# A change to a kernel

A Trainium2 kernel in raw Bass. Each change is traced through the code before it is run; then its result is given, and at the end why.

## The inputs

From the reference program:

~~~python
D_MODEL = 2048
BATCH = 1
SEQ = 256
DEPTH = 1
CTX_LEN = 256
GRID_W = 64
MLA_HEADS = 8
QK_NOPE_DIM = 128
QK_ROPE_DIM = 64
V_HEAD_DIM = 128
Q_LORA_RANK = 512
KV_LORA_RANK = 256
MLA_WIDTH = MLA_HEADS * V_HEAD_DIM
ATTN_SCALE = (QK_NOPE_DIM + QK_ROPE_DIM) ** -0.5
ROPE_BASE = 10000.0
Q_BLOCK = 128
CONV_WIDTH = D_MODEL - MLA_WIDTH
CONV_K = 3
Q_END = Q_LORA_RANK
KV_END = Q_END + KV_LORA_RANK
KR_END = KV_END + QK_ROPE_DIM
IN_COLS = KR_END + 3 * CONV_WIDTH
N_EXPERTS = 32
N_EXPERT_GROUPS = 4
TOPK_GROUPS = 2
TOP_K = 4
EXPERT_FF = 256
SHARED_FF = 512
ROUTED_SCALE = 2.5
N_MOD = 6
NORM_EPS = 1e-6
kernel_name = "hybrid_mla_shortconv_moe_dit_block"
_drawn_inputs = setup_inputs
def setup_inputs(seed: int = 0) -> dict:
    key = jax.random.key(seed)
    ks = jax.random.split(key, 26)
    f32 = jnp.float32
    def nrm(k, shape, s):
        return jax.random.normal(k, shape, f32) * s
    def gain(k, shape):
        return 1.0 + 0.02 * jax.random.normal(k, shape, f32)
    d = D_MODEL
    return {
        "x": nrm(ks[0], (BATCH, SEQ, d), 1.0),
        "c": nrm(ks[1], (BATCH, d), 1.0),
        "ctx": nrm(ks[2], (BATCH, CTX_LEN, d), 1.0),
        "c_ctx": nrm(ks[3], (d,), 1.0),
        "w_mod": nrm(ks[4], (DEPTH, d, N_MOD * d), 0.5 * d ** -0.5),
        "b_mod": nrm(ks[5], (DEPTH, N_MOD * d), 0.02),
        "attn_norm": gain(ks[6], (DEPTH, d)),
        "w_in": nrm(ks[7], (DEPTH, d, IN_COLS), d ** -0.5),
        "q_a_norm": gain(ks[8], (DEPTH, Q_LORA_RANK)),
        "w_q_b": nrm(ks[9], (DEPTH, Q_LORA_RANK, MLA_HEADS * (QK_NOPE_DIM + QK_ROPE_DIM)), Q_LORA_RANK ** -0.5),
        "kv_a_norm": gain(ks[10], (DEPTH, KV_LORA_RANK)),
        "w_kv_b": nrm(ks[11], (DEPTH, KV_LORA_RANK, MLA_HEADS * (QK_NOPE_DIM + V_HEAD_DIM)), KV_LORA_RANK ** -0.5),
        "conv_w": nrm(ks[12], (DEPTH, CONV_K, CONV_WIDTH), CONV_K ** -0.5),
        "o_norm_mla": gain(ks[13], (DEPTH, MLA_WIDTH)),
        "o_norm_conv": gain(ks[14], (DEPTH, CONV_WIDTH)),
        "w_out": nrm(ks[15], (DEPTH, d, d), d ** -0.5),
        "ffn_norm": gain(ks[16], (DEPTH, d)),
        "w_router": nrm(ks[17], (DEPTH, d, N_EXPERTS), d ** -0.5),
        "router_bias": nrm(ks[18], (DEPTH, N_EXPERTS), 0.01),
        "w_exp_gate": nrm(ks[19], (DEPTH, N_EXPERTS, d, EXPERT_FF), d ** -0.5),
        "w_exp_up": nrm(ks[20], (DEPTH, N_EXPERTS, d, EXPERT_FF), d ** -0.5),
        "w_exp_down": nrm(ks[21], (DEPTH, N_EXPERTS, EXPERT_FF, d), EXPERT_FF ** -0.5),
        "w_sh_gate": nrm(ks[22], (DEPTH, d, SHARED_FF), d ** -0.5),
        "w_sh_up": nrm(ks[23], (DEPTH, d, SHARED_FF), d ** -0.5),
        "w_sh_down": nrm(ks[24], (DEPTH, SHARED_FF, d), SHARED_FF ** -0.5),
        "final_norm": gain(ks[25], (d,)),
    }
def setup_inputs(seed=0):
    import zlib
    import numpy as np
    out = dict(_drawn_inputs(seed))
    spreads = {}
    factors = {'attn_norm': 3.251,
     'q_a_norm': 7.341,
     'o_norm_mla': 3.425,
     'o_norm_conv': 3.056,
     'final_norm': 2.717}
    for name, (base, spread) in spreads.items():
        noise = np.random.default_rng([zlib.crc32(name.encode()), seed]).standard_normal(out[name].shape)
        drawn = base * np.exp(spread * noise) if base else spread * noise
        out[name] = __import__('jax').numpy.asarray(drawn.astype(out[name].dtype))
    for name, factor in factors.items():
        out[name] = (out[name] * factor).astype(out[name].dtype)
    return out
~~~

## The kernel

This version passes the check below. Parts that the changes do not touch are left out, as marked.

~~~python
from contextlib import ExitStack
import numpy as np
import concourse.bass as bass
from concourse import mybir
from concourse.alu_op_type import AluOpType as ALU
ACT = mybir.ActivationFunctionType
AX = mybir.AxisListType
F32 = mybir.dt.float32
BF16 = mybir.dt.bfloat16
I32 = mybir.dt.int32
P = 128
D = 2048
T = 256
KC = D // P
HEADS, NOPE, ROPE, VD = 8, 128, 64, 128
QL, KVL = 512, 256
CW = D - HEADS * VD
KR0 = QL + KVL
CONV0 = KR0 + ROPE
NE, NG, FF = 32, 4, 256
EPS = 1e-6
SCALE = float(NOPE + ROPE) ** -0.5
GRID_W = 64
ROUTED_SCALE = 2.5
TOP_K = 4
SLOTS = 64
PASSES = T // SLOTS
BIG = 1e30
C_ID, C_ONE, C_ROTQ, C_DUP, C_ROTK = 0, 128, 256, 384, 512
C_COS, C_SIN, C_SEL2, C_SUM4, C_TRI, C_IOTA, C_LOW, C_HALF = 640, 896, 1152, 1160, 1192, 1320, 1384, 1400
NCONST = 1401
V_AN, V_QN, V_KN, V_CW, V_OM, V_OC, V_FN = 0, 16, 20, 22, 46, 54, 62
NVEC = 78
# ... lines 34 to 61 left out
def block_kernel(nc, x, c, ctx_in, c_ctx, w_mod, b_mod, attn_norm, w_in, q_a_norm, w_q_b, kv_a_norm, w_kv_b,
                 conv_w, o_norm_mla, o_norm_conv, w_out, ffn_norm, w_router, router_bias,
                 w_exp_gate, w_exp_up, w_exp_down, w_sh_gate, w_sh_up, w_sh_down, final_norm, consts, out):
    with ExitStack() as stack:
        def sb(name, shape, dt=F32):
            return stack.enter_context(nc.sbuf_tensor(name, shape, dt))
        def sem(name):
            return stack.enter_context(nc.semaphore(name))
# ... lines 70 to 77 left out
        modT = sb("modT", [P, 96, 2])
# ... lines 79 to 90 left out
        amul2 = sb("amul2", [P, KC])
# ... lines 92 to 102 left out
        more = sb("more", [P, NE // 2], I32)
# ... lines 104 to 115 left out
        down = [slot[4 + u].rearrange("p (k n) -> p k n", k=2) for u in range(2)]
# ... lines 117 to 143 left out
        xg = nreg[:, 0:2048].rearrange("p (c s) -> p c s", c=KC)
# ... lines 145 to 150 left out
        before, iota = cst[:, C_TRI:C_TRI + P], cst[:, C_IOTA:C_IOTA + SLOTS]
        low = cst[:, C_LOW:C_LOW + NG * NG].rearrange("p (a b) -> p a b", a=NG)
        ps = stack.enter_context(nc.psum_tensor("ps", [P, 8, 512], F32))
# ... lines 154 to 181 left out
                                                  sem("hT_dve"))
        split_act, split_ready = sem("split_act"), sem("split_ready")
        rt_rows, rt_copied, rt_full, rt_sig, mask_ready, rank_full, rank_ready = (
            sem("rt_rows"), sem("rt_copied"), sem("rt_full"), sem("rt_sig"), sem("mask_ready"), sem("rank_full"),
            sem("rank_ready"))
        sh_gate, sh_up, sh_silu, sh_act, sh_down = (sem("sh_gate"), sem("sh_up"), sem("sh_silu"), sem("sh_act"),
                                                          sem("sh_down"))
        gu_in = [sem(f"gu_in{q}") for q in range(4)]
        gu_used = [sem(f"gu_used{q}") for q in range(4)]
        down_in, down_used = sem("down_in"), [sem(f"down_used{u}") for u in range(2)]
        pick_ready, pickw_ready, gx_full, gx_act, gx_dve, pickT_full, pickT_out = (
            sem("pick_ready"), sem("pickw_ready"), sem("gx_full"), sem("gx_act"), sem("gx_dve"), sem("pickT_full"),
            sem("pickT_out"))
        gu_full, silu_done, act_ready, actT_full, actT_out, dn_full, ye_out, sc_full, y_add = (
            sem("gu_full"), sem("silu_done"), sem("act_ready"), sem("actT_full"), sem("actT_out"), sem("dn_full"),
            sem("ye_out"), sem("sc_full"), sem("y_add"))
        mean_sq, root, mean_wide, root_wide = sem("mean_sq"), sem("root"), sem("mean_wide"), sem("root_wide")
        fin_h, fin_sq, fin_done, stored = sem("fin_h"), sem("fin_sq"), sem("fin_done"), sem("stored")
        v_step = sem("v_step")
# ... lines 201 to 206 left out
        wu = w_exp_up[0].rearrange("e (c p) n -> p e c n", p=P)
        wd = w_exp_down[0].rearrange("e (c p) n -> p e c n", p=P)
        sg = w_sh_gate[0].rearrange("(c p) n -> p c n", p=P)
        su = w_sh_up[0].rearrange("(c p) n -> p c n", p=P)
        sd = w_sh_down[0].rearrange("(c p) n -> p c n", p=P)
        def k_of(s, k):
            return slot[s].rearrange("p (k n) -> p k n", k=k)
        FIRST = 0
        MOD_SLOTS = [0, 1, 2, 5]
        W_OUT = [(n, half) for n in range(4) for half in (1, 0)]
        USES = 10
        WO_USE = [(j % 3, USES + j // 3 + 1) for j in range(len(W_OUT))]
        SH_USE = [14, 14, 13, 1, 1, 5]
        block = stack.enter_context(nc.Block())
        @block.sync
        def _(sp):
# ... lines 223 to 231 left out
            def load_mod(g, u):
                for half in range(2):
                    s = MOD_SLOTS[2 * u + half]
                    sp.dma_start(k_of(s, 8), wm[:, 8 * half:8 * half + 8, bass.ds(g * 512, 512)])\
                      .then_inc(w_full[s], 16)
# ... lines 237 to 250 left out
            def load_group(i, u):
                for q in range(4):
                    if q == 3:
                        sp.wait_ge(mod_rows, 4 * i + u + 8)
                    elif not (i is FIRST and u == 0):
                        sp.wait_ge(m_used[q], 4 * i + u)
                    sp.dma_start(mslot[q], wm[:, 4 * q:4 * q + 4, bass.ds((4 * i + u + 8) * 512, 512)])\
                      .then_inc(m_full[q], 16)
            def load_conv(i, s, col):
                sp.dma_start(k_of(s, KC), wi[:, :, bass.ds(col + i * 256, 256)]).then_inc(w_full[s], 16)
            sp.wait_ge(q_full, 2)
            load_conv(0, 0, CONV0 + CW)
# ... lines 263 to 289 left out
            sp.dma_start(wr[:, :, :], w_router[0].rearrange("(c p) n -> p c n", p=P)).then_inc(router_in, 16)
            sp.dma_start(rb[:, :], router_bias.to_broadcast([P, NE])).then_inc(router_in, 16)
            for j, ((n, half), (s, use)) in enumerate(zip(W_OUT, WO_USE)):
                if j < 3:
# ... lines 294 to 308 left out
            sp.wait_ge(split_ready, 2)
            sp.dma_start(k_of(3, KC), su[:, :, FF:2 * FF]).then_inc(w_full[3], 16)
            def load_quarter(i, q):
                for u in range(2):
                    for g, src in ((0, wg), (1, wu)):
                        sp.dma_start(gu[:, q, u, g, :, :].rearrange("p k n -> p (k n)").rearrange("p (k n) -> p k n", k=4),
                                     src[:, bass.ds(2 * i + u, 1), 4 * q:4 * q + 4, :]
                                     .rearrange("p a c n -> p (a c) n")).then_inc(gu_in[q], 16)
            def load_down(i):
                for u in range(2):
                    if i is not FIRST:
                        sp.wait_ge(down_used[u], i)
                    sp.dma_start(down[u], wd[:, bass.ds(2 * i + u, 1), :, :].rearrange("p a c n -> p (a c) n"))\
                      .then_inc(down_in, 16)
            sp.wait_ge(sh_gate, 2)
            load_quarter(0, 0)
            sp.wait_ge(sh_up, 2)
            load_quarter(0, 1)
            sp.wait_ge(sh_gate, 4)
            load_quarter(0, 2)
            sp.wait_ge(sh_up, 4)
            load_quarter(0, 3)
            sp.wait_ge(sh_down, 16)
            load_down(FIRST)
            with sp.Fori(1, NE // 2) as i:
                for q in range(4):
                    sp.wait_ge(gu_used[q], i)
                    load_quarter(i, q)
                load_down(i)
            sp.wait_ge(gu_used[0], NE // 2)
            sp.dma_start(gainB, final_norm.rearrange("(a d) -> a d", a=1).to_broadcast([P, D])).then_inc(gain_in, 16)
            for t in range(2):
# ... lines 341 to 344 left out
        def _(pool):
            nc.gpsimd.memset(csT[:, :, :], 0.0).then_inc(zeroed, 1)
            nc.gpsimd.memset(upad[:, :, :], 0.0).then_inc(zeroed, 1)
            roots = [0]
            def power(v):
                roots[0] += 1
                pool.wait_ge(mean_sq, roots[0])
                nc.gpsimd.tensor_tensor(v, v, cst[:, C_HALF:C_HALF + 1].to_broadcast(list(v.shape)), ALU.pow)\
                    .then_inc(root, 1)
            power(tiny[:, 8:12])
            pool.wait_ge(mods_ready, 1)
            for m in range(8):
                if m >= 2:
                    pool.wait_ge(diag_used, m - 1)
                for j in range(4):
                    at = (2 if m < 4 else 5) * KC + 4 * (m % 4) + j
                    ins = nc.gpsimd.tensor_scalar(diag[:, m % 2, 128 * j:128 * j + 128], ident, modT[:, at, 0:1],
                                                  None, ALU.mult)
                ins.then_inc(diag_ready, 1)
            for at in (10, 11, 14, 15):
                power(stat[:, at:at + 1])
        @block.tensor
        def _(pe):
            def mm(o, l, r, start, stop):
                return nc.tensor.matmul(o, l, r, start=start, stop=stop)
# ... lines 370 to 374 left out
            def mod_cols_of(n, b):
                pe.wait_ge(part_full, n + 1)
                if n is not FIRST:
                    pe.wait_ge(modT_done, n)
                for j in range(4):
                    ins = mm(ps[:, 5, 8 * b + 2 * j:8 * b + 2 * j + 2], part[:, b, 128 * j:128 * j + 128], sel2,
                             True, True)
                ins.then_inc(mod_cols, 1)
            def first_groups(i, first):
                for u in range(2):
                    if not first:
# ... lines 386 to 440 left out
            mm(ps[:, 2, :], cst[:, C_DUP:C_DUP + P], krs[:, :], True, True)
            mm(ps[:, 3, 0:T], cst[:, C_ROTK:C_ROTK + P], krs[:, 0:T], True, True).then_inc(kr_mm, 1)
            pe.wait_ge(mean_wide, 2)
            pe.wait_ge(kr_done, 1)
            pe.wait_ge(kv_out, 2)
            def conv_blocks(i, s, first_bank):
                pe.wait_ge(w_full[s], 16 * i + 16 * 6)
                w = k_of(s, KC)
                for m in range(2):
                    for k in range(KC):
                        ins = mm(ps[:, first_bank + m, 0:T], w[:, k, 128 * m:128 * m + 128], nT[:, k, 0:T],
                                 k == 0, k == KC - 1)
                    ins.then_inc(conv_full, 1)
            def group_rows(i, u):
                for k in range(KC):
                    q = k // 4
                    if k % 4 == 0:
                        pe.wait_ge(m_full[q], 16 * (4 * i + u) + 16)
                    ins = mm(ps[32 * (k % 4):32 * (k % 4) + 32, 6 + u % 2, :], csT[:, k, :], mslot[q][:, k % 4, :],
                             k < 4, k >= 12)
                    if k % 4 == 3:
                        ins.then_inc(m_used[q] if q < 3 else mod_rows, 1)
# ... lines 463 to 479 left out
            def project(j, width, steps):
                if j >= 4:
                    pe.wait_ge(proj_dve if j % 2 else proj_act, (j - 4) // 2 + 1)
                for n, (ls, r) in enumerate(steps):
                    for u, l in enumerate(ls):
                        rows_ = slice(P // len(ls) * u, P // len(ls) * (u + 1))
                        ins = mm(ps[rows_, j % 4, 0:width], l, r, n == 0, n == len(steps) - 1)
                ins.then_inc(proj_full, 1)
            def rotate(p):
                pe.wait_ge(proj_act, 3 * (p // 2) + p % 2 + 1)
                if p >= 2:
                    pe.wait_ge(qr_ready, p - 1)
                mm(ps[:, 6 + p % 2, 0:T], cst[:, C_ROTQ:C_ROTQ + P], qraw[:, p % 2, :], True, True).then_inc(rot_full, 1)
            pe.wait_ge(q_ready, 1)
            for s in range(2):
# ... lines 495 to 517 left out
            for m in range(8):
                pe.wait_ge(diag_ready, m + 1)
                if m >= 2:
                    pe.wait_ge(gate_done, m - 1)
                mm(ps[:, 6 + m % 2, :], ones, diag[:, m % 2, :], True, True).then_inc(diag_used, 1)
            pe.wait_ge(proj_act, 14)
            pe.wait_ge(proj_dve, 14)
            def scores(n):
                h, t = n // 2, n % 2
                r = 64 * (h % 2)
                if n >= 2:
                    pe.wait_ge(exp_done, n - 1)
                mm(ps[:, n % 2, :], qnT[:, h, 128 * t:128 * t + 128], knT[:, h, :], True, False)
                mm(ps[:, n % 2, :], qrT[r:r + 64, h // 2, 128 * t:128 * t + 128], krT[r:r + 64, :], False, True)\
                    .then_inc(score_full, 1)
            def head_square(h):
                if h == 0:
                    pe.wait_ge(gate_done, 8)
                pe.wait_ge(msq, h + 1)
                mm(ps[:, 7, 0:T], ones, sqr[:, h % 4, :], h == 0, h == 7).then_inc(msq_used, 1)
# ... lines 538 to 594 left out
            for t in range(2):
                ins = mm(ps[:, 5, 32 * t:32 * t + 32], part[:, 0, 128 * t:128 * t + 128], sum4, True, True)
            ins.then_inc(rt_full, 1)
            for u in range(2):
# ... lines 599 to 608 left out
                if u == 0:
                    pe.wait_ge(mask_ready, 1)
                    mm(ps[:, 5, 0:32], before, mask[:, 0, :], True, True)
                    mm(ps[:, 5, 32:64], ones, mask[:, 0, :], True, False)
                    mm(ps[:, 5, 32:64], before, mask[:, 1, :], False, True)
                    mm(ps[:, 5, 64:96], ones, mask[:, 0, :], True, False)
                    mm(ps[:, 5, 64:96], ones, mask[:, 1, :], False, True).then_inc(rank_full, 1)
                    pe.wait_ge(rank_ready, 1)
                w = k_of(4 + u, 2)
                pe.wait_ge(w_full[4 + u], 16 * SH_USE[4 + u])
                pe.wait_ge(sh_act, 2 * u + 2)
                for j in range(8):
                    t, m = j // 4, j % 4
                    if 8 * u + j >= 4:
                        pe.wait_ge(y_add, 8 * u + j - 3)
                    for k in range(2):
                        ins = mm(ps[:, 4 + m, :], shT[:, k, 128 * t:128 * t + 128], w[:, k, 512 * m:512 * m + 512],
                                 k == 0, k == 1)
                    ins.then_inc(sh_down, 1)
            def pair_pass(i, t, last):
                pe.wait_ge(pick_ready, t + 1)
                for b in range(4):
                    if b >= 2:
                        pe.wait_ge((gx_act, gx_dve)[b % 2], 2 * t + 1)
                    for j in range(4):
                        k = 4 * b + j
                        for n in range(6):
                            ins = mm(ps[:, b % 2, 128 * j:128 * j + 128], parts[n % 3][:, n // 3, 128 * k:128 * k + 128],
                                     pick[:, n // 3, :], n == 0, n == 5)
                    ins.then_inc(gx_full, 1)
                pe.wait_ge(pickw_ready, t + 1)
                for j in range(2):
                    ins = nc.tensor.transpose(ps[:, 3, 128 * j:128 * j + 128], pickw[:, j, :], ident)
                ins.then_inc(pickT_full, 1)
                for q in range(4):
                    pe.wait_ge(gu_in[q], 64 * i + 64)
                    pe.wait_ge((gx_act, gx_dve)[q % 2], 2 * t + (q // 2 + 1))
                    for k in range(4):
                        for u in range(2):
                            ins = mm(ps[64 * u:64 * u + 64, 2, :], xg[:, 4 * q + k, 64 * u:64 * u + 64],
                                     gu[:, q, u, :, k, :], q == 0 and k == 0, q == 3 and k == 3)
                    if q == 3:
                        ins.then_inc(gu_full, 1)
                    elif last:
                        ins.then_inc(gu_used[q], 1)
                pe.wait_ge(act_ready, t + 1)
                for k in range(2):
                    ins = nc.tensor.transpose(ps[:, 3, 256 + 128 * k:384 + 128 * k], act[:, 1, 128 * k:128 * k + 128], ident)
                    if k == 0 and last:
                        ins.then_inc(gu_used[3], 1)
                ins.then_inc(actT_full, 1)
                pe.wait_ge(down_in, 32 * i + 32)
                pe.wait_ge(actT_out, t + 1)
                def scatter(n):
                    pe.wait_ge(ye_out, 4 * t + (n + 1))
                    for h in range(2):
                        m = 2 * n + h
                        pe.wait_ge(y_add, 8 * t + (16 + max(m - 1, 0)))
                        ins = mm(ps[:, 6 + h, :], pickT[:, 128 * h:128 * h + 128], ye[:, 512 * n:512 * n + 512], True, True)
                        if n == 2 and h == 0 and last:
                            ins.then_inc(down_used[1], 1)
                    ins.then_inc(sc_full, 1)
                for n in range(4):
                    if n >= 2:
                        pe.wait_ge(ye_out, 4 * t + (n - 1))
                    for k in range(2):
                        for u in range(2):
                            ins = mm(ps[64 * u:64 * u + 64, 4 + n % 2, :], actT[:, k, 64 * u:64 * u + 64],
                                     down[u][:, k, 512 * n:512 * n + 512], k == 0, k == 1)
                            if n == 3 and k == 1 and u == 0 and last:
                                ins.then_inc(down_used[0], 1)
                    ins.then_inc(dn_full, 1)
                    if n == 0:
                        pe.wait_ge(pickT_out, t + 1)
                    else:
                        scatter(n - 1)
                scatter(3)
            passes = pe.alloc_register("pe_passes")
            pe.reg_mov(passes, 0)
            pe.wait_ge(rank_ready, 1)
            pe.wait_ge(y_add, 16)
            with pe.Fori(0, NE // 2) as i:
                extra = pe.value_load(more[0:1, bass.ds(i, 1)], min_val=0, max_val=PASSES - 1)
                with pe.If(extra > 0):
                    with pe.Fori(1, extra + 1):
                        pair_pass(i, pe.snap(passes, min_val=0, max_val=64), False)
                        pe.reg_add(passes, passes, 1)
                pair_pass(i, pe.snap(passes, min_val=0, max_val=64), True)
                pe.reg_add(passes, passes, 1)
        @block.scalar
        def _(sc):
            def copy(o, i_):
                return nc.scalar.activation(o, i_, ACT.Copy)
            sc.wait_ge(small_in, 16 * 11)
            nc.scalar.activation(csil[:, :], crow[:, :], ACT.Silu).then_inc(silu_c, 1)
            sc.wait_ge(x_in, 16)
            for t in range(2):
                nc.scalar.activation(nreg[:, 2048 * t:2048 * t + 2048], xres[:, t, :], ACT.Square,
                                     accum_out=stat[:, t:t + 1]).then_inc(squares, 1)
            sc.wait_ge(ctx_ld, 16)
            for t in range(2):
                nc.scalar.activation(nreg[:, 2048 * t + 4096:2048 * t + 6144], ctxs[:, t, :], ACT.Square,
                                     accum_out=stat[:, t + 2:t + 3]).then_inc(squares, 1)
            def rows_out(n, bank, b, first):
                sc.wait_ge(mod_rows, n + 1)
                if not first:
                    sc.wait_ge(mod_cols, n - 1)
                copy(part[:, b, :], ps[:, bank, :]).then_inc(part_full, 1)
            rows_out(0, 6, 0, True)
            rows_out(1, 7, 1, True)
            with sc.Fori(1, 4) as i:
                rows_out(2 * i, 6, 0, False)
                rows_out(2 * i + 1, 7, 1, False)
            sc.wait_ge(amul_ready, 1)
            for k in range(KC):
                sc.wait_ge(xT_full, k + 1)
                nc.scalar.activation(nT[:, k, T:2 * T], ps[:, 2 * (k % 2) + 1, 0:T], ACT.Identity, bias=modT[:, k, 1:2],
                                     scale=amul[:, k, 1:2]).then_inc(nT_ctx, 1)
            for m in range(4):
                sc.wait_ge(q_full, m + 1)
# ... lines 729 to 735 left out
            def square_root(v):
                wide[0] += 1
                sc.wait_ge(mean_wide, wide[0])
                nc.scalar.activation(v, v, ACT.Sqrt).then_inc(root_wide, 1)
# ... lines 740 to 771 left out
            def exponentials(n):
                sc.wait_ge(neg_max, n + 1)
                if n >= 2:
                    sc.wait_ge(pT_full, n - 1)
                nc.scalar.activation(prob[:, n % 2, :], ps[:, n % 2, :], ACT.Exp, bias=stat[:, 4 + n % 2:5 + n % 2],
                                     scale=SCALE, accum_out=stat[:, 6 + n % 2:7 + n % 2]).then_inc(exp_done, 1)
            def head_square(h):
                sc.wait_ge(o_out, h + 1)
                if h >= 4:
                    sc.wait_ge(msq_used, h - 3)
                nc.scalar.activation(sqr[:, h % 4, :], oT[:, h, :], ACT.Square).then_inc(msq, 1)
            sc.wait_ge(csq_used, 8)
            exponentials(0)
            for n in range(2 * HEADS):
# ... lines 786 to 791 left out
                copy(pT[:, h % 2, :, 128 * (n % 2):128 * (n % 2) + 128],
                     ps[:, 2 + n % 2, :].rearrange("p (k q) -> p k q", k=4)).then_inc(pT_out, 1)
                if n % 2 and h:
                    head_square(h - 1)
            head_square(HEADS - 1)
# ... lines 797 to 801 left out
            for b in range(0, 8, 2):
                sc.wait_ge(hT_full, b + 1)
                for k in (2 * b, 2 * b + 1):
                    ins = nc.scalar.activation(hT[:, k, :], ps[:, b % 4, T * (k % 2):T * (k % 2) + T], ACT.Identity,
                                               bias=modT[:, 3 * KC + k, 0:1], scale=amul2[:, k:k + 1])
                ins.then_inc(hT_act, 1)
            sc.wait_ge(hT_full, 8)
# ... lines 809 to 811 left out
            nc.scalar.activation(sig[:, :, :], ps[:, 5, 0:64].rearrange("p (t e) -> p t e", t=2), ACT.Sigmoid)\
                .then_inc(rt_sig, 1)
            for t in range(2):
                copy(parts[0][:, t, :], xh[:, t, :]).then_inc(split_act, 1)
            for n in range(4):
                sc.wait_ge(sh_gate, n + 1)
                if n >= 2:
                    sc.wait_ge(sh_act, n - 1)
                nc.scalar.activation(shS[:, n % 2, :], ps[:, n % 2, 0:T], ACT.Silu).then_inc(sh_silu, 1)
            def pair_pass(t):
                for b in (0, 2):
                    sc.wait_ge(gx_full, 4 * t + (b + 1))
                    for j in range(4):
                        k = 4 * b + j
                        ins = nc.scalar.activation(xg[:, k, :], ps[:, b % 2, 128 * j:128 * j + 128], ACT.Identity,
                                                   bias=modT[:, 3 * KC + k, 0:1], scale=amul2[:, k:k + 1])
                    ins.then_inc(gx_act, 1)
                sc.wait_ge(pickT_full, t + 1)
                copy(pickT[:, :], ps[:, 3, 0:256]).then_inc(pickT_out, 1)
                sc.wait_ge(gu_full, t + 1)
                nc.scalar.activation(act[:, 0, :], ps[:, 2, 0:FF], ACT.Silu).then_inc(silu_done, 1)
                sc.wait_ge(actT_full, t + 1)
                copy(actT[:, :, :].rearrange("p k s -> p (k s)"), ps[:, 3, 256:512]).then_inc(actT_out, 1)
                for n in range(4):
                    sc.wait_ge(dn_full, 4 * t + (n + 1))
                    copy(ye[:, 512 * n:512 * n + 512], ps[:, 4 + n % 2, :]).then_inc(ye_out, 1)
            passes = sc.alloc_register("act_passes")
            sc.reg_mov(passes, 0)
            sc.wait_ge(rank_ready, 1)
            with sc.Fori(0, NE // 2) as i:
                extra = sc.value_load(more[0:1, bass.ds(i, 1)], min_val=0, max_val=PASSES - 1)
                with sc.If(extra > 0):
                    with sc.Fori(1, extra + 1):
                        pair_pass(sc.snap(passes, min_val=0, max_val=64))
                        sc.reg_add(passes, passes, 1)
                pair_pass(sc.snap(passes, min_val=0, max_val=64))
                sc.reg_add(passes, passes, 1)
            for t in range(2):
                sc.wait_ge(fin_h, t + 1)
                nc.scalar.activation(hT.rearrange("p c t -> p (c t)")[:, 2048 * t:2048 * t + 2048], xres[:, t, :],
                                     ACT.Square, accum_out=stat[:, 12 + t:13 + t]).then_inc(fin_sq, 1)
        @block.vector
        def _(ve):
            V = nc.vector
            steps = [0]
            def link(ins):
                steps[0] += 1
                ins.then_inc(v_step, 1)
                ve.wait_ge(v_step, steps[0])
            roots = [0]
            wide = [0]
            def rsqrt_wide(o, i_, n):
                V.tensor_scalar(o, i_, 1.0 / n, EPS, ALU.mult, ALU.add).then_inc(mean_wide, 1)
                wide[0] += 1
                ve.wait_ge(root_wide, wide[0])
                link(V.reciprocal(o, o))
            def rsqrt(o, i_, n):
                V.tensor_scalar(o, i_, 1.0 / n, EPS, ALU.mult, ALU.add).then_inc(mean_sq, 1)
                roots[0] += 1
                ve.wait_ge(root, roots[0])
# ... lines 872 to 880 left out
            for t in range(2):
                V.tensor_scalar(xs[:, t, :], xres[:, t, :], tiny[:, 8 + t:9 + t], None, ALU.mult).then_inc(xs_ready, 1)
            for t in range(2):
                V.tensor_scalar(ctxs[:, t, :], ctxs[:, t, :], tiny[:, 10 + t:11 + t], None, ALU.mult).then_inc(xs_ready, 1)
            def cols_out(n, b):
                ve.wait_ge(mod_cols, n + 1)
                V.tensor_copy(modT[:, bass.ds(4 * n, 4), :], ps[:, 5, 8 * b:8 * b + 8].rearrange("p (c v) -> p c v", v=2))\
                    .then_inc(modT_done, 1)
# ... lines 889 to 894 left out
            V.scalar_tensor_tensor(out=amul[:, :, :], in0=modT[:, 16:32, :], scalar=1.0,
                                   in1=vecT[:, V_AN:V_AN + KC].unsqueeze(2).to_broadcast([P, KC, 2]),
                                   op0=ALU.add, op1=ALU.mult).then_inc(amul_ready, 1)
            ve.wait_ge(amul_ready, 1)
            for k in range(KC):
# ... lines 900 to 917 left out
            link(V.tensor_tensor(krs[:, 0:T], ps[:, 3, 0:T], sinT, ALU.mult))
            V.tensor_tensor(krT[:, 0:T], krT[:, 0:T], krs[:, 0:T], ALU.add).then_inc(kr_done, 1)
            ve.wait_ge(q_out, 4)
            ve.wait_ge(kv_out, 2)
# ... lines 922 to 929 left out
                def tap(j, m):
                    return vecT[:, bass.ds(V_CW + 8 * j + m + 2 * i, 1)]
# ... lines 932 to 956 left out
            V.scalar_tensor_tensor(out=amul2[:, :].rearrange("p (c a) -> p c a", a=1), in0=modT[:, 64:80, 0:1], scalar=1.0,
                                   in1=vecT[:, V_FN:V_FN + KC].rearrange("p (c a) -> p c a", a=1),
                                   op0=ALU.add, op1=ALU.mult).then_inc(mods_ready, 1)
            def rope(p):
                ve.wait_ge(rot_full, p + 1)
                ve.wait_ge(proj_act, 3 * (p // 2) + p % 2 + 1)
                link(V.tensor_tensor(ycv[:, p % 2, :], ps[:, 6 + p % 2, 0:T], sinT, ALU.mult))
                link(V.tensor_tensor(qrT[:, p, :], qraw[:, p % 2, :], cosT, ALU.mult))
                V.tensor_tensor(qrT[:, p, :], qrT[:, p, :], ycv[:, p % 2, :], ALU.add).then_inc(qr_ready, 1)
            for j in range(1, 28, 2):
                ve.wait_ge(proj_full, j + 1)
# ... lines 968 to 987 left out
            def maximum(n):
                ve.wait_ge(score_full, n + 1)
                link(V.tensor_reduce(tiny[:, 16 + n % 2:17 + n % 2], ps[:, n % 2, :], AX.X, ALU.max))
                V.tensor_scalar(stat[:, 4 + n % 2:5 + n % 2], tiny[:, 16 + n % 2:17 + n % 2], -SCALE, None, ALU.mult)\
                    .then_inc(neg_max, 1)
            def head_out(h):
                ve.wait_ge(o_full, h + 1)
                V.tensor_copy(oT[:, h, :], ps[:, 4 + 2 * (h % 2), 0:T]).then_inc(o_out, 1)
            maximum(0)
            for n in range(2 * HEADS):
# ... lines 998 to 1003 left out
                link(V.reciprocal(inverse, stat[:, 6 + n % 2:7 + n % 2]))
                V.tensor_scalar(prob[:, n % 2, :], prob[:, n % 2, :], inverse, None, ALU.mult).then_inc(p_ready, 1)
                if n % 2 and n > 1:
                    head_out(n // 2 - 1)
# ... lines 1008 to 1021 left out
            for t in range(2):
                ve.wait_ge(hsq, t + 1)
                rsqrt(stat[:, 10 + t:11 + t], stat[:, 8 + t:9 + t], D)
                V.tensor_scalar(xh[:, t, :], xres[:, t, :], stat[:, 10 + t:11 + t], None, ALU.mult).then_inc(xh_ready, 1)
            for b in range(1, 8, 2):
                ve.wait_ge(hT_full, b + 1)
# ... lines 1028 to 1076 left out
            link(V.tensor_tensor(sel[:, :, :], sel[:, :, :], scan[:, 1, :, :], ALU.mult))
            V.tensor_tensor(mask[:, :, :], mask[:, :, :], sel[:, :, :], ALU.add).then_inc(mask_ready, 1)
            ve.wait_ge(mask_ready, 1)
            link(V.tensor_tensor(comb[:, :, :], sig[:, :, :], mask[:, :, :], ALU.mult))
# ... lines 1081 to 1093 left out
            link(V.scalar_tensor_tensor(out=rank[:, 0, :, :], in0=ps[:, 5, 0:64].rearrange("p (t e) -> p t e", t=2),
                                        scalar=1.0, in1=mask[:, :, :], op0=ALU.add, op1=ALU.mult))
            link(V.tensor_scalar(rank[:, 0, :, :], rank[:, 0, :, :], -1.0, None, ALU.add))
            for n in range(1, PASSES):
                V.tensor_scalar(rank[:, n, :, :], rank[:, 0, :, :], -float(SLOTS * n), None, ALU.add)
            pairs = cnt.rearrange("p (i u) -> p i u", u=2)
            big = scan[:, 0, 1, 0:16]
            link(V.tensor_tensor(big.unsqueeze(2), pairs[:, :, 0:1], pairs[:, :, 1:2], ALU.max))
            acc, one = scan[:, 1, 0, 0:16], scan[:, 1, 1, 0:16]
            link(V.tensor_scalar(acc, big, SLOTS + 0.5, None, ALU.is_gt))
            for n in range(2, PASSES):
                link(V.tensor_scalar(one, big, SLOTS * n + 0.5, None, ALU.is_gt))
                link(V.tensor_tensor(acc, acc, one, ALU.add))
            V.tensor_copy(more[:, :], acc).then_inc(rank_ready, 1)
            for u in range(2):
                for m in range(2):
# ... lines 1110 to 1115 left out
                for j in range(8):
                    t, m = j // 4, j % 4
                    ve.wait_ge(sh_down, 8 * u + j + 1)
                    y = yacc[:, t, 512 * m:512 * m + 512]
                    if u == 0:
                        V.tensor_copy(y, ps[:, 4 + m, :]).then_inc(y_add, 1)
                    else:
                        ve.wait_ge(y_add, j + 1)
                        V.tensor_tensor(y, y, ps[:, 4 + m, :], ALU.add).then_inc(y_add, 1)
            def pair_pass(i, t, n):
                for j in range(2):
                    for u in range(2):
                        ins = V.tensor_scalar(pick[:, j, 64 * u:64 * u + 64], iota,
                                              slots[:, bass.ds(n * (2 * NE) + j * NE + 2 * i + u, 1)], None, ALU.is_equal)
                ins.then_inc(pick_ready, 1)
                for j in range(2):
                    for u in range(2):
                        ins = V.tensor_scalar(pickw[:, j, 64 * u:64 * u + 64], iota,
                                              slots[:, bass.ds(n * (2 * NE) + j * NE + 2 * i + u, 1)],
                                              weights[:, bass.ds(j * NE + 2 * i + u, 1)], ALU.is_equal, ALU.mult)
                ins.then_inc(pickw_ready, 1)
                for b in (1, 3):
                    ve.wait_ge(gx_full, 4 * t + (b + 1))
                    for j in range(4):
                        k = 4 * b + j
                        ins = V.tensor_scalar(xg[:, k, :], ps[:, b % 2, 128 * j:128 * j + 128], amul2[:, k:k + 1],
                                              modT[:, 3 * KC + k, 0:1], ALU.mult, ALU.add)
                    ins.then_inc(gx_dve, 1)
                ve.wait_ge(silu_done, t + 1)
                V.tensor_tensor(act[:, 1, :], ps[:, 2, FF:2 * FF], act[:, 0, :], ALU.mult).then_inc(act_ready, 1)
                for m in range(8):
                    h, q = m % 2, m // 2
                    if h == 0:
                        ve.wait_ge(sc_full, 4 * t + (q + 1))
                    y = yacc[:, h, 512 * q:512 * q + 512]
                    V.tensor_tensor(y, y, ps[:, 6 + h, :], ALU.add).then_inc(y_add, 1)
                ve.wait_ge(y_add, 8 * t + 24)
            slots = rank[:, :, :, :].rearrange("p n t e -> p (n t e)")
            weights = comb[:, :, :].rearrange("p t e -> p (t e)")
            passes = ve.alloc_register("dve_passes")
            ve.reg_mov(passes, 0)
            ve.wait_ge(y_add, 16)
            ve.wait_ge(rank_ready, 1)
            with ve.Fori(0, NE // 2) as i:
                extra = ve.value_load(more[0:1, bass.ds(i, 1)], min_val=0, max_val=PASSES - 1)
                with ve.If(extra > 0):
                    with ve.Fori(1, extra + 1) as n:
                        pair_pass(i, ve.snap(passes, min_val=0, max_val=64), n)
                        ve.reg_add(passes, passes, 1)
                pair_pass(i, ve.snap(passes, min_val=0, max_val=64), 0)
                ve.reg_add(passes, passes, 1)
            for t in range(2):
                link(V.tensor_tensor(yacc[:, t, :], yacc[:, t, :], gfB, ALU.mult))
                V.tensor_tensor(xres[:, t, :], xres[:, t, :], yacc[:, t, :], ALU.add).then_inc(fin_h, 1)
            ve.wait_ge(gain_in, 16)
            for t in range(2):
                ve.wait_ge(fin_sq, t + 1)
                rsqrt(stat[:, 14 + t:15 + t], stat[:, 12 + t:13 + t], D)
                V.scalar_tensor_tensor(out=xres[:, t, :], in0=xres[:, t, :], scalar=stat[:, 14 + t:15 + t],
                                       in1=gainB, op0=ALU.mult, op1=ALU.mult).then_inc(fin_done, 1)
_INS = ["x", "c", "ctx", "c_ctx", "w_mod", "b_mod", "attn_norm", "w_in", "q_a_norm", "w_q_b", "kv_a_norm", "w_kv_b",
        "conv_w", "o_norm_mla", "o_norm_conv", "w_out", "ffn_norm", "w_router", "router_bias",
        "w_exp_gate", "w_exp_up", "w_exp_down", "w_sh_gate", "w_sh_up", "w_sh_down", "final_norm"]
def kernel(**inputs):
    import concourse.bacc as _bacc
    from concourse.bass_utils import run_bass_kernel_spmd as _run
    nc = _bacc.Bacc("TRN2", target_bir_lowering=False, num_devices=1)
    arrays = {f"in_{name}": np.ascontiguousarray(inputs[name]) for name in _INS}
    arrays["in_consts"] = constants()
    args = [nc.dram_tensor(name, a.shape, F32, kind="ExternalInput").ap() for name, a in arrays.items()]
    args.append(nc.dram_tensor("out", (1, T, D), F32, kind="ExternalOutput").ap())
    block_kernel(nc, *args)
    r = _run(nc, [arrays], core_ids=[0])
    return r.results[0]["out"]
~~~

## The check

Each version is built for the chip and then run in the instruction-level simulator with its race detector on. The run must end, and the outputs must be finite and agree with the reference within bounds. A version can fail by a data race, a semaphore race, a deadlock, NaN or inf, wrong values, a read of memory that it has not written, or a refusal by the build. The simulator fills memory that was never written with NaN and refuses most reads of bytes that still belong to an earlier tile.

## Change 1, to the kernel above

~~~diff
--- before.py
+++ after.py
@@ -188,7 +188,8 @@
                                                           sem("sh_down"))
         gu_in = [sem(f"gu_in{q}") for q in range(4)]
         gu_used = [sem(f"gu_used{q}") for q in range(4)]
-        down_in, down_used = sem("down_in"), [sem(f"down_used{u}") for u in range(2)]
+        down_in = [sem(f"down_in{n}") for n in range(4)]
+        down_used = [sem(f"down_used{n}") for n in range(4)]
         pick_ready, pickw_ready, gx_full, gx_act, gx_dve, pickT_full, pickT_out = (
             sem("pick_ready"), sem("pickw_ready"), sem("gx_full"), sem("gx_act"), sem("gx_dve"), sem("pickT_full"),
             sem("pickT_out"))
@@ -315,11 +316,13 @@
                                      src[:, bass.ds(2 * i + u, 1), 4 * q:4 * q + 4, :]
                                      .rearrange("p a c n -> p (a c) n")).then_inc(gu_in[q], 16)
             def load_down(i):
-                for u in range(2):
+                for n in range(4):
                     if i is not FIRST:
-                        sp.wait_ge(down_used[u], i)
-                    sp.dma_start(down[u], wd[:, bass.ds(2 * i + u, 1), :, :].rearrange("p a c n -> p (a c) n"))\
-                      .then_inc(down_in, 16)
+                        sp.wait_ge(down_used[n], i)
+                    for u in range(2):
+                        sp.dma_start(down[u][:, :, 512 * n:512 * n + 512],
+                                     wd[:, bass.ds(2 * i + u, 1), :, 512 * n:512 * n + 512]
+                                     .rearrange("p a c n -> p (a c) n")).then_inc(down_in[n], 16)
             sp.wait_ge(sh_gate, 2)
             load_quarter(0, 0)
             sp.wait_ge(sh_up, 2)
@@ -625,9 +628,10 @@
                         ins = mm(ps[:, 4 + m, :], shT[:, k, 128 * t:128 * t + 128], w[:, k, 512 * m:512 * m + 512],
                                  k == 0, k == 1)
                     ins.then_inc(sh_down, 1)
-            def pair_pass(i, t, last):
-                pe.wait_ge(pick_ready, t + 1)
-                for b in range(4):
+            def gather(t, banks, last=False):
+                for b in banks:
+                    if b == 0:
+                        pe.wait_ge(pick_ready, t + 1)
                     if b >= 2:
                         pe.wait_ge((gx_act, gx_dve)[b % 2], 2 * t + 1)
                     for j in range(4):
@@ -635,7 +639,10 @@
                         for n in range(6):
                             ins = mm(ps[:, b % 2, 128 * j:128 * j + 128], parts[n % 3][:, n // 3, 128 * k:128 * k + 128],
                                      pick[:, n // 3, :], n == 0, n == 5)
+                            if last and b == j == n == 0:
+                                ins.then_inc(gu_used[3], 1)
                     ins.then_inc(gx_full, 1)
+            def pair_pass(i, t, last, ahead=True):
                 pe.wait_ge(pickw_ready, t + 1)
                 for j in range(2):
                     ins = nc.tensor.transpose(ps[:, 3, 128 * j:128 * j + 128], pickw[:, j, :], ident)
@@ -651,13 +658,14 @@
                         ins.then_inc(gu_full, 1)
                     elif last:
                         ins.then_inc(gu_used[q], 1)
+                if ahead:
+                    gather(t + 1, (0, 1), last)
                 pe.wait_ge(act_ready, t + 1)
                 for k in range(2):
                     ins = nc.tensor.transpose(ps[:, 3, 256 + 128 * k:384 + 128 * k], act[:, 1, 128 * k:128 * k + 128], ident)
-                    if k == 0 and last:
-                        ins.then_inc(gu_used[3], 1)
                 ins.then_inc(actT_full, 1)
-                pe.wait_ge(down_in, 32 * i + 32)
+                if ahead:
+                    gather(t + 1, (2, 3))
                 pe.wait_ge(actT_out, t + 1)
                 def scatter(n):
                     pe.wait_ge(ye_out, 4 * t + (n + 1))
@@ -665,17 +673,18 @@
                         m = 2 * n + h
                         pe.wait_ge(y_add, 8 * t + (16 + max(m - 1, 0)))
                         ins = mm(ps[:, 6 + h, :], pickT[:, 128 * h:128 * h + 128], ye[:, 512 * n:512 * n + 512], True, True)
-                        if n == 2 and h == 0 and last:
-                            ins.then_inc(down_used[1], 1)
+                        if n < 3 and h == 0 and last:
+                            ins.then_inc(down_used[n + 1], 1)
                     ins.then_inc(sc_full, 1)
                 for n in range(4):
+                    pe.wait_ge(down_in[n], 32 * i + 32)
                     if n >= 2:
                         pe.wait_ge(ye_out, 4 * t + (n - 1))
                     for k in range(2):
                         for u in range(2):
                             ins = mm(ps[64 * u:64 * u + 64, 4 + n % 2, :], actT[:, k, 64 * u:64 * u + 64],
                                      down[u][:, k, 512 * n:512 * n + 512], k == 0, k == 1)
-                            if n == 3 and k == 1 and u == 0 and last:
+                            if n == 1 and k == u == 0 and last:
                                 ins.then_inc(down_used[0], 1)
                     ins.then_inc(dn_full, 1)
                     if n == 0:
@@ -686,15 +695,20 @@
             passes = pe.alloc_register("pe_passes")
             pe.reg_mov(passes, 0)
             pe.wait_ge(rank_ready, 1)
+            gather(0, range(4))
             pe.wait_ge(y_add, 16)
-            with pe.Fori(0, NE // 2) as i:
+            def extra_passes(i):
                 extra = pe.value_load(more[0:1, bass.ds(i, 1)], min_val=0, max_val=PASSES - 1)
                 with pe.If(extra > 0):
-                    with pe.Fori(1, extra + 1):
+                    with pe.Fori(0, extra):
                         pair_pass(i, pe.snap(passes, min_val=0, max_val=64), False)
                         pe.reg_add(passes, passes, 1)
+            with pe.Fori(0, NE // 2 - 1) as i:
+                extra_passes(i)
                 pair_pass(i, pe.snap(passes, min_val=0, max_val=64), True)
                 pe.reg_add(passes, passes, 1)
+            extra_passes(NE // 2 - 1)
+            pair_pass(NE // 2 - 1, pe.snap(passes, min_val=0, max_val=64), False, ahead=False)
         @block.scalar
         def _(sc):
             def copy(o, i_):
@@ -818,34 +832,44 @@
                 if n >= 2:
                     sc.wait_ge(sh_act, n - 1)
                 nc.scalar.activation(shS[:, n % 2, :], ps[:, n % 2, 0:T], ACT.Silu).then_inc(sh_silu, 1)
-            def pair_pass(t):
-                for b in (0, 2):
-                    sc.wait_ge(gx_full, 4 * t + (b + 1))
-                    for j in range(4):
-                        k = 4 * b + j
-                        ins = nc.scalar.activation(xg[:, k, :], ps[:, b % 2, 128 * j:128 * j + 128], ACT.Identity,
-                                                   bias=modT[:, 3 * KC + k, 0:1], scale=amul2[:, k:k + 1])
-                    ins.then_inc(gx_act, 1)
+            def tokens_out(t, b):
+                sc.wait_ge(gx_full, 4 * t + (b + 1))
+                for j in range(4):
+                    k = 4 * b + j
+                    ins = nc.scalar.activation(xg[:, k, :], ps[:, b % 2, 128 * j:128 * j + 128], ACT.Identity,
+                                               bias=modT[:, 3 * KC + k, 0:1], scale=amul2[:, k:k + 1])
+                ins.then_inc(gx_act, 1)
+            def pair_pass(t, ahead=True):
                 sc.wait_ge(pickT_full, t + 1)
                 copy(pickT[:, :], ps[:, 3, 0:256]).then_inc(pickT_out, 1)
                 sc.wait_ge(gu_full, t + 1)
                 nc.scalar.activation(act[:, 0, :], ps[:, 2, 0:FF], ACT.Silu).then_inc(silu_done, 1)
+                if ahead:
+                    tokens_out(t + 1, 0)
                 sc.wait_ge(actT_full, t + 1)
                 copy(actT[:, :, :].rearrange("p k s -> p (k s)"), ps[:, 3, 256:512]).then_inc(actT_out, 1)
+                if ahead:
+                    tokens_out(t + 1, 2)
                 for n in range(4):
                     sc.wait_ge(dn_full, 4 * t + (n + 1))
                     copy(ye[:, 512 * n:512 * n + 512], ps[:, 4 + n % 2, :]).then_inc(ye_out, 1)
             passes = sc.alloc_register("act_passes")
             sc.reg_mov(passes, 0)
             sc.wait_ge(rank_ready, 1)
-            with sc.Fori(0, NE // 2) as i:
+            tokens_out(0, 0)
+            tokens_out(0, 2)
+            def extra_passes(i):
                 extra = sc.value_load(more[0:1, bass.ds(i, 1)], min_val=0, max_val=PASSES - 1)
                 with sc.If(extra > 0):
-                    with sc.Fori(1, extra + 1):
+                    with sc.Fori(0, extra):
                         pair_pass(sc.snap(passes, min_val=0, max_val=64))
                         sc.reg_add(passes, passes, 1)
+            with sc.Fori(0, NE // 2 - 1) as i:
+                extra_passes(i)
                 pair_pass(sc.snap(passes, min_val=0, max_val=64))
                 sc.reg_add(passes, passes, 1)
+            extra_passes(NE // 2 - 1)
+            pair_pass(sc.snap(passes, min_val=0, max_val=64), ahead=False)
             for t in range(2):
                 sc.wait_ge(fin_h, t + 1)
                 nc.scalar.activation(hT.rearrange("p c t -> p (c t)")[:, 2048 * t:2048 * t + 2048], xres[:, t, :],
@@ -1122,27 +1146,36 @@
                     else:
                         ve.wait_ge(y_add, j + 1)
                         V.tensor_tensor(y, y, ps[:, 4 + m, :], ALU.add).then_inc(y_add, 1)
-            def pair_pass(i, t, n):
+            def picks(i, n):
                 for j in range(2):
                     for u in range(2):
                         ins = V.tensor_scalar(pick[:, j, 64 * u:64 * u + 64], iota,
                                               slots[:, bass.ds(n * (2 * NE) + j * NE + 2 * i + u, 1)], None, ALU.is_equal)
                 ins.then_inc(pick_ready, 1)
+            def weighted_picks(i, n):
                 for j in range(2):
                     for u in range(2):
                         ins = V.tensor_scalar(pickw[:, j, 64 * u:64 * u + 64], iota,
                                               slots[:, bass.ds(n * (2 * NE) + j * NE + 2 * i + u, 1)],
                                               weights[:, bass.ds(j * NE + 2 * i + u, 1)], ALU.is_equal, ALU.mult)
                 ins.then_inc(pickw_ready, 1)
-                for b in (1, 3):
-                    ve.wait_ge(gx_full, 4 * t + (b + 1))
-                    for j in range(4):
-                        k = 4 * b + j
-                        ins = V.tensor_scalar(xg[:, k, :], ps[:, b % 2, 128 * j:128 * j + 128], amul2[:, k:k + 1],
-                                              modT[:, 3 * KC + k, 0:1], ALU.mult, ALU.add)
-                    ins.then_inc(gx_dve, 1)
+            def tokens_out(t, b):
+                ve.wait_ge(gx_full, 4 * t + (b + 1))
+                for j in range(4):
+                    k = 4 * b + j
+                    ins = V.tensor_scalar(xg[:, k, :], ps[:, b % 2, 128 * j:128 * j + 128], amul2[:, k:k + 1],
+                                          modT[:, 3 * KC + k, 0:1], ALU.mult, ALU.add)
+                ins.then_inc(gx_dve, 1)
+            def pair_pass(t, ahead):
+                if ahead:
+                    picks(*ahead)
+                    ve.wait_ge(pickT_full, t + 1)
+                    weighted_picks(*ahead)
                 ve.wait_ge(silu_done, t + 1)
                 V.tensor_tensor(act[:, 1, :], ps[:, 2, FF:2 * FF], act[:, 0, :], ALU.mult).then_inc(act_ready, 1)
+                if ahead:
+                    tokens_out(t + 1, 1)
+                    tokens_out(t + 1, 3)
                 for m in range(8):
                     h, q = m % 2, m // 2
                     if h == 0:
@@ -1154,16 +1187,30 @@
             weights = comb[:, :, :].rearrange("p t e -> p (t e)")
             passes = ve.alloc_register("dve_passes")
             ve.reg_mov(passes, 0)
+            left = ve.alloc_register("dve_left")
+            ve.wait_ge(rank_ready, 1)
+            def extra_of(i):
+                return ve.value_load(more[0:1, bass.ds(i, 1)], min_val=0, max_val=PASSES - 1)
+            first = extra_of(0)
+            picks(0, first)
+            weighted_picks(0, first)
+            tokens_out(0, 1)
+            tokens_out(0, 3)
             ve.wait_ge(y_add, 16)
-            ve.wait_ge(rank_ready, 1)
-            with ve.Fori(0, NE // 2) as i:
-                extra = ve.value_load(more[0:1, bass.ds(i, 1)], min_val=0, max_val=PASSES - 1)
+            def extra_passes(i):
+                extra = extra_of(i)
                 with ve.If(extra > 0):
-                    with ve.Fori(1, extra + 1) as n:
-                        pair_pass(i, ve.snap(passes, min_val=0, max_val=64), n)
+                    ve.reg_mov(left, extra)
+                    with ve.Fori(0, extra):
+                        ve.reg_add(left, left, -1)
+                        pair_pass(ve.snap(passes, min_val=0, max_val=64), (i, ve.snap(left, min_val=0, max_val=PASSES - 2)))
                         ve.reg_add(passes, passes, 1)
-                pair_pass(i, ve.snap(passes, min_val=0, max_val=64), 0)
+            with ve.Fori(0, NE // 2 - 1) as i:
+                extra_passes(i)
+                pair_pass(ve.snap(passes, min_val=0, max_val=64), (i + 1, extra_of(i + 1)))
                 ve.reg_add(passes, passes, 1)
+            extra_passes(NE // 2 - 1)
+            pair_pass(ve.snap(passes, min_val=0, max_val=64), None)
             for t in range(2):
                 link(V.tensor_tensor(yacc[:, t, :], yacc[:, t, :], gfB, ALU.mult))
                 V.tensor_tensor(xres[:, t, :], xres[:, t, :], yacc[:, t, :], ALU.add).then_inc(fin_h, 1)
~~~

### Trace

1. The diff, in order.
 - Semaphores: `down_in` becomes four, `down_used` four.
 - `load_down`: each expert pair's down weights arrive as four 512-column pieces, two DMAs per `down_in[n]`.
 - PE: gather is split out of `pair_pass` (banks 0, 1; `pick`, `parts`, `gx_full`). Pass t now gathers for t+1, and `gu_used[3]` moves to that gather's first matmul.
 - PE: `down_used` increments move. The loop becomes 15 trips plus a peeled pair with `last=False, ahead=False`.
 - ACT: `tokens_out` is split out and run one pass ahead. The loop is peeled.
 - DVE: `picks`, `weighted_picks` and `tokens_out` run one pass ahead. A register `left` counts slot blocks down. The loop is peeled.

2. Down weights. Can a piece be overwritten while read? At n=0 four matmuls read columns 0:512 of both `down[u]`. `down_used[0]` fires on the first matmul of n=1, and `down_used[n + 1]` on the first matmul of `scatter(n)`, which follows the matmuls of n+1. The Trainium skill says matmuls start and complete in program order, so each increment follows all readers of its piece. For i=1, SP waits for 1 and has it from pair 0; for i=15 it waits for 15 and the 15 loop trips give 15. `down_in[n]` gains 2·16=32 per pair, and PE waits `32 * i + 32`. The next pair's DMAs are issued only after `down_used[n]`, hence after that wait, so partial counts from two pairs cannot mix. Closed.

3. `pick`. `picks` for t+1 overwrites what gather(t) reads. DVE reached it through `tokens_out(t, 3)`, which waited `gx_full` ≥ 4t+4, so all four gather blocks of t were complete. For t=0 that is the prologue's 4. `pickw` is rewritten only after `pickT_full` ≥ t+1, on the last of the two transposes. Closed.

4. Banks 0 and 1. Gather(t+1, (0, 1)) follows the gate/up loop, whose q=2 and q=3 waits are `gx_act` ≥ 2t+2 and `gx_dve` ≥ 2t+2: both banks of t are evacuated. For b=2 and b=3 of t+1 the waits are 2(t+1)+1, the third and fourth-trip values for t=0 being 3 and 3; these come from `tokens_out(t+1, 0)` and `(t+1, 1)`. For the prologue gather, issued before `y_add` ≥ 16: the former users are the shared gate blocks read by the Silu. PE's `sh_act` ≥ 4 wait precedes; the DVE lines producing it are left out. Bank 4 to 7 reads by the remaining additions do not meet banks 0 and 1.

5. `xg`. ACT and DVE write blocks for t+1 while pass t read them. Both wait for `gx_full` ≥ 4t+5 or more, incremented by PE matmuls issued after all gate/up matmuls of t, which complete earlier in order. Closed.

6. Bank 3 and SBUF copies. `act` transposes follow `act_ready`, which follows `silu_done`, which is after the `pickT` copy on ACT's FIFO. Next pass's `pickw` transposes follow PE's `actT_out` ≥ t+1. `pickT` is rewritten only after `pickT_full` ≥ t+2, issued after `scatter(3)` of t. `act` and bank 2 are ordered by `act_ready` and the next `gu_full`. Closed.

7. Circular waits in the steady state? DVE issues `picks` (pick_ready t+2) before it waits for `silu_done`; PE needs pick_ready t+2 only after its gate/up matmuls. ACT waits `gx_full` 4t+5 after `silu_done`, and PE needs nothing more from ACT before giving it. PE's b=2 needs ACT's first block, b=3 DVE's; both are issued before their second blocks. No cycle.

8. Slot order. With extra=2 the prologue or previous pair picks n=2; the two extra passes set `left` to 1 then 0, so blocks 2, 1, 0 are used. Extra=3 gives at most `left`=2, the declared PASSES − 2. With extra=0, `extra_of(i + 1)` gives 0. The sum does not depend on the order. Closed.

9. `gu_used` counts. Increments: q=0, 1, 2 by `elif last: ins.then_inc(gu_used[q], 1)`, and q=3 by gather with `last`. `last` is True only in `pe.Fori(0, NE // 2 - 1)`, i = 0..14: 15 each. Extra passes pass False; the peeled pair has `pair_pass(NE // 2 - 1, ..., False, ahead=False)`: none. SP's `sp.Fori(1, NE // 2)` waits at most 15: satisfied. Is anything else waiting?

10. After that loop stands `sp.wait_ge(gu_used[0], NE // 2)`, a wait for 16, outside every hunk. Before the change the 16 loop trips each incremented once, ending at 16. Now the count ends at 15. Could a left-out line supply one more? In the passing code an extra increment would let SP's `wait_ge(gu_used[q], i)` reload quarter 0 one pair early, so the printed counts leave no room for it, and the diff adds none.

11. What follows: SP never issues the `gainB` DMA, so `gain_in` stays at 0. DVE stops at `ve.wait_ge(gain_in, 16)` after its two `fin_h` additions, and `fin_done` is never raised. SP itself never leaves its wait for the 16th increment, so its later work is not reached. PE and ACT finish their streams and cannot help.

12. Weighing. The riskiest memory reuses (`pick`, `xg`, banks 0 and 1) are ordered by the waits in steps 3 to 5. The one fault is certain on every schedule and for every routing: `gu_used[0]` reaches 15 while SP waits for 16. The run is expected to hang near the end, before the output is stored.

Verdict before the run: it deadlocks (chance of passing: 3 in 100).

### Result

The version deadlocked.

~~~text
DeadlockException: Deadlock detected!
simulate(): machine quiescent with 7 timeline(s) still parked — deadlock:
  The program has branches, so an instruction said to be still to come may never run.
  Core 0: SP is stuck at I-456 (DMACopy, kernel.py:342): gu_used0 (Sem202) is 15 and must be >= 16. Everything found on this core that adds to it has run; PE I-2328 (Matmult, kernel.py:372) is the last in program order.
  Core 0: ACT is stuck at I-4716 (EventSemaphore, just after kernel.py:875): barrier_Pool_Activation_PE_DVE_SP_release (Sem97) is 0 and must be >= 1. PL I-4725 (EventSemaphore) would add 4, but comes 5 instructions after I-512, where PL is stuck.
  Core 0: DVE is stuck at I-4702 (EventSemaphore, just before kernel.py:893): gain_in (Sem105) is 0 and must be >= 16. SP I-456 (DMACopy, kernel.py:342) would add 16, but SP is stuck at it.
  Core 0: PE is stuck at I-4718 (EventSemaphore, just after kernel.py:372): barrier_Pool_Activation_PE_DVE_SP_release (Sem97) is 0 and must be >= 1. PL I-4725 (EventSemaphore) would add 4, but comes 5 instructions after I-512, where PL is stuck.
  Core 0: PL is stuck at I-512 (TensorTensor, kernel.py:355): mean_sq (Sem230) is 3 and must be >= 4. DVE I-4703 (TensorScalarPtr, kernel.py:893) would add 1, but comes 1 instruction after I-4702, where DVE is stuck; 1 more instruction would add to it.
~~~

## Trying a fix

Step 10 found this fault: `gu_used0 (Sem202) is 15 and must be >= 16` at SP I-456 is its missing sixteenth count. The peeled pair must signal after its own quarter 0 reads; passing `last` as True supplies that, whereas lowering SP's wait would drop the ordering.

~~~diff
--- before.py
+++ after.py
@@ -709,5 +709,5 @@
                 pe.reg_add(passes, passes, 1)
             extra_passes(NE // 2 - 1)
-            pair_pass(NE // 2 - 1, pe.snap(passes, min_val=0, max_val=64), False, ahead=False)
+            pair_pass(NE // 2 - 1, pe.snap(passes, min_val=0, max_val=64), True, ahead=False)
         @block.scalar
         def _(sc):
~~~

`gu_used[0]` reaches 16 after the last pair's quarter 0 matmuls, so SP issues the `gainB` load and DVE passes `gain_in`. `gu_used[1]`, `gu_used[2]` and all four `down_used` also reach 16, beyond SP's last printed waits for 15; each such increment follows PE's wait for the load that SP issued after that wait. `gu_used[3]` stays at 15, which suffices. The remaining risk is a fault in the output stage, which the deadlock hid. Chance of passing: 92 in 100.

The patched version passed the check.

The run confirms that the sixteenth increment was all this check lacked: the `gainB` load, the final normalisation and the store now run to the end. The patch cures the fault and adds no wait. The lines that place `gainB` are left out: that it lies on quarter 0's bytes, so that SP's wait for 16 is needed, is inferred from that wait. No run tested the change's other hunks alone, and the patched version was not run on a chip.

## Why change 1 failed

The rule is arithmetic in the code: a wait for at least a count above the total of all increments never ends. Before the change all 16 pairs ran inside the loop with `True`, so the same wait was met, after the last use of quarter 0. A chip would hang too, since PE's program holds no sixteenth increment; this is not run.

The trace in hindsight. The forecast before the run was right, by the right cause. Steps 9 and 10 decided it. Step 11's chain through `gainB` and `gain_in` matches the message; it leaves out Pool, which parks in its wait on `mean_sq`, and the barrier at which PE and ACT park after their streams.

Step 10 argued that no left-out line adds a sixteenth increment; the message confirms it. Step 4 rested on left-out DVE lines for the shared-gate use of banks 0 and 1. The patched version leaves the memory reuses of steps 2 to 6 as they were, and its pass agrees with those steps in the simulator only.

To carry over. When a change alters how often a semaphore is incremented, as a peeled last trip with its increments switched off does, recount the total against every wait on it, including waits after the waiting engine's loop that the diff does not touch.
